# A change to a kernel

A Trainium2 kernel in raw Bass. Each change is traced through the code before it is run; then its result is given, and at the end why.

## The inputs

From the reference program:

~~~python
D_MODEL = 2048
BATCH = 1
SEQ = 1024
DEPTH = 1
CHUNK = 64
N_MEM = 256
EPS = 1e-6
A_HEADS = 16
A_KV_HEADS = 2
A_HEAD_DIM = 64
WINDOW = 128
WINDOW_CHUNKS = WINDOW // CHUNK
A_WIDTH = A_HEADS * A_HEAD_DIM
B_HEADS = 4
B_HEAD_DIM = 128
B_WIDTH = B_HEADS * B_HEAD_DIM
IDX_HEADS = 4
IDX_DIM = 64
TOPK_MAX = 256
Q_BLOCK = 128
C_HEADS = 4
C_HEAD_DIM = 128
C_WIDTH = C_HEADS * C_HEAD_DIM
MIX_WIDTH = A_WIDTH + B_WIDTH + C_WIDTH
N_BUCKETS = 32
MAX_DISTANCE = 1024
N_BIAS_HEADS = A_HEADS + B_HEADS
SPLIT_SIZES = (A_WIDTH, A_KV_HEADS * A_HEAD_DIM, A_KV_HEADS * A_HEAD_DIM,
               B_WIDTH, B_WIDTH, B_WIDTH,
               IDX_HEADS * IDX_DIM, IDX_DIM, IDX_HEADS,
               C_WIDTH, MIX_WIDTH)
IN_WIDTH = sum(SPLIT_SIZES)
kernel_name = "hybrid_chunk_causal_swa_dsa_memory_block"
_drawn_inputs = setup_inputs
def setup_inputs(seed: int = 0) -> dict:
    key = jax.random.key(seed)
    ks = jax.random.split(key, 10)
    f32 = jnp.float32
    x = jax.random.normal(ks[0], (BATCH, SEQ, D_MODEL), f32)
    mem = jax.random.normal(ks[1], (BATCH, N_MEM, D_MODEL), f32)
    g_norm = 1.0 + 0.01 * jax.random.normal(ks[2], (DEPTH, D_MODEL), f32)
    w_in = jax.random.normal(ks[3], (DEPTH, D_MODEL, IN_WIDTH), f32) * D_MODEL ** -0.5
    sinks = jax.random.normal(ks[4], (DEPTH, A_HEADS), f32)
    rel_bias = 0.5 * jax.random.normal(ks[5], (N_BUCKETS, N_BIAS_HEADS), f32)
    g_mem = 1.0 + 0.01 * jax.random.normal(ks[6], (DEPTH, D_MODEL), f32)
    w_mem_kv = jax.random.normal(ks[7], (DEPTH, D_MODEL, 2 * C_WIDTH), f32) * D_MODEL ** -0.5
    w_out = jax.random.normal(ks[8], (DEPTH, MIX_WIDTH, D_MODEL), f32) * MIX_WIDTH ** -0.5
    g_final = 1.0 + 0.01 * jax.random.normal(ks[9], (D_MODEL,), f32)
    return {"x": x, "mem": mem, "g_norm": g_norm, "w_in": w_in, "sinks": sinks,
            "rel_bias": rel_bias, "g_mem": g_mem, "w_mem_kv": w_mem_kv,
            "w_out": w_out, "g_final": g_final}
def setup_inputs(seed=0):
    import zlib
    import numpy as np
    out = dict(_drawn_inputs(seed))
    spreads = {}
    factors = {'g_norm': 8.0, 'sinks': 8.0, 'g_mem': 8.0, 'g_final': 5.571}
    for name, (base, spread) in spreads.items():
        noise = np.random.default_rng([zlib.crc32(name.encode()), seed]).standard_normal(out[name].shape)
        drawn = base * np.exp(spread * noise) if base else spread * noise
        out[name] = __import__('jax').numpy.asarray(drawn.astype(out[name].dtype))
    for name, factor in factors.items():
        out[name] = (out[name] * factor).astype(out[name].dtype)
    return out
~~~

## The kernel

This version passes the check below. Parts that the changes do not touch are left out, as marked.

~~~python
import math
from contextlib import ExitStack
import concourse.bass as bass
from concourse import mybir
F32 = mybir.dt.float32
F32R = mybir.dt.float32r
BF16 = mybir.dt.bfloat16
ALU = mybir.AluOpType
ACT = mybir.ActivationFunctionType
AX = mybir.AxisListType
P = 128
SEQ, D = 1024, 2048
KT = D // P
NB = SEQ // P
NMEM = 256
EPS = 1e-6
CHUNK = 64
TOPK = 256
ROUNDS = TOPK // 8
NBUCKET, MAXDIST = 32, 1024
AH, BH, CH = 16, 4, 4
A_SCALE = 64 ** -0.5
BC_SCALE = 128 ** -0.5
MASKED = -3.0e38
TAKEN = -3.3e38
BELOW_MASKED = -3.2e38
C_AQ, C_AK, C_AV = 0, 1024, 1152
C_BQ, C_BK, C_BV = 1280, 1792, 2304
C_IQ, C_IK = 2816, 3072
C_CQ, C_GATE = 3140, 3652
IKW = 68
MEM_TILES = 8
T_AK, T_AV, T_IQ, T_IK, T_Q0 = 8, 9, 10, 12, 13
T_LOOP = 14
T_B = T_LOOP + 24
T_BHEAD = T_B + 2
T_ALL = T_BHEAD + 13
N_OUT = 4 * T_ALL
B_POS = [0, 3, 6, 10, 14, 18, 22, 26]
B_LAST = [0, 2, 4, 6, 9, 12, 15, 18]
def bucket_edges():
    half, exact = NBUCKET // 2, NBUCKET // 4
    def bucket(rel):
        n = abs(rel)
        if n < exact:
            b = n
        else:
            b = min(half - 1, exact + int(math.log(n / exact) / math.log(MAXDIST / exact) * (half - exact)))
        return b + (half if rel > 0 else 0)
    out, first = [], -(SEQ - 1)
    for rel in range(-(SEQ - 1) + 1, P + 1):
        if rel == P or bucket(rel) != bucket(first):
            out.append((first, rel, bucket(first)))
            first = rel
    return out
def mix_tile(m):
    return m + 12 if m < 4 else m - 4
class Semaphores:
    def __init__(self, sem):
        self.const_loaded = sem("const_loaded")
        self.rb_loaded = sem("rb_loaded")
        self.rb_scaled = sem("rb_scaled")
        self.v_built = sem("v_built")
        self.va_stored = sem("va_stored")
        self.vb_stored = sem("vb_stored")
# ... lines 66 to 71 left out
        self.zeroed = sem("zeroed")
        self.mem_loaded0 = sem("mem_loaded0")
        self.mem_loaded1 = sem("mem_loaded1")
        self.g_loaded = sem("g_loaded")
        self.sq_done = sem("sq_done")
        self.ms_done = sem("ms_done")
        self.rt_done = sem("rt_done")
        self.rstd_done = sem("rstd_done")
        self.normed = sem("normed")
        self.turned = sem("turned")
        self.tr_hi = sem("tr_hi")
        self.tr_lo = sem("tr_lo")
        self.w_high = sem("w_high")
        self.w_low = sem("w_low")
        self.w_used = sem("w_used")
        self.pg_free = sem("pg_free")
        self.pq_free = sem("pq_free")
        self.stage_ready = sem("stage_ready")
        self.v_turned = sem("v_turned")
# ... lines 91 to 101 left out
        self.isc_done = sem("isc_done")
        self.isc_st0 = sem("isc_st0")
        self.isc_st1 = sem("isc_st1")
        self.mask_done = sem("mask_done")
# ... lines 106 to 113 left out
        self.sink_ready = sem("sink_ready")
# ... lines 115 to 118 left out
        self.neg_ready = sem("neg_ready")
        self.probs_ready = sem("probs_ready")
# ... lines 121 to 145 left out
def hybrid_layer(nc, x, mem, g_norm, w_in, sinks, rel_bias, g_mem, w_mem_kv, w_out, g_final, out):
    ctx = ExitStack()
    with ctx:
        def dram(name, shape, dt=F32):
            return nc.dram_tensor(name, shape, dt, kind="Internal").ap()
        VA_LEN, VB_LEN = 384, 1152
# ... lines 152 to 161 left out
        def at(name, shape, dt, offset):
            return nc.alloc_sbuf_tensor_at(name, shape, dt, offset=offset)
        def take(nbytes):
            end[0] += nbytes
            return end[0] - nbytes
        KB = 1024
        R1 = take(128 * KB)
        hn_hi = at("hn_hi", [P, KT, SEQ], F32R, R1)
        hn_lo = at("hn_lo", [P, KT, SEQ], F32R, R1 + 64 * KB)
        mem_raw = at("mem_raw", [P, 2, D], F32, R1 + 96 * KB)
        gmem_b = at("gmem_b", [P, D], F32, R1 + 112 * KB)
# ... lines 173 to 178 left out
        R3 = take(32 * KB)
        memT_hi = at("memT_hi", [P, KT, NMEM], F32R, R3)
        memT_lo = at("memT_lo", [P, KT, NMEM], F32R, R3 + 16 * KB)
        SA = at("SA", [P, 3, 2, 257], F32, R3)
        SB = at("SB", [P, 2, SEQ], F32, R3)
        acc = at("acc", [P, 2, SEQ], F32, R3)
        av_stage = at("av_stage", [P, SEQ], F32, R3)
        PT = at("PT", [P, SEQ], F32, R3 + 8 * KB)
        relu_s = at("relu_s", [P, 2, SEQ], F32, R3 + 8 * KB)
        W = at("W", [P, SEQ], F32, R3 + 12 * KB)
# ... lines 189 to 198 left out
        x_raw = at("x_raw", [P, 2, D], F32, R4)
# ... lines 200 to 205 left out
        biasB = at("biasB", [P, SEQ], F32, R4 + 12 * KB)
        x_res = at("x_res", [P, 4, 512], F32, R4)
        R5 = take(16 * KB)
        VA = at("VA", [AH, VA_LEN], F32, R5)
        VB = at("VB", [BH, VB_LEN], F32, R5 + 2 * KB)
        mk = at("mk", [P, CH, NMEM], F32, R5)
        bk0 = at("bk0", [P, SEQ], F32, R5)
        mv = at("mv", [P, 2, CH, P], F32, R5 + 4 * KB)
        kz1 = at("kz1", [P, 2, SEQ], F32, R5)
        bv0 = at("bv0", [P, NB, P], F32, R5 + 4 * KB)
        gx_b = at("gx_b", [P, D], F32, R5 + 8 * KB)
# ... lines 217 to 220 left out
        R6 = take(6 * KB)
        biasA = at("biasA", [P, 2, 256], F32, R6 + 2 * KB)
        maskB = at("maskB", [P, 2, SEQ], BF16, R6)
        mask_s = at("mask_s", [P, SEQ], BF16, R6 + 4 * KB)
        mv_stage = at("mv_stage", [P, NMEM], F32, R6)
        mk_now = at("mk_now", [P, NMEM], F32, R6)
        mv_now = at("mv_now", [P, 2, P], F32, R6 + KB)
        sq_junk = at("sq_junk", [P, D], BF16, R6)
        ident = at("ident", [P, P], F32, take(512))
        sinks8 = at("sinks8", [P, AH], F32, take(64))
# ... lines 231 to 242 left out
        ssum = at("ssum", [P, 4], F32, take(32))
        ms = at("ms", [P, 4], F32, take(32))
        masked = at("masked", [CHUNK, CHUNK], F32, take(256))
        rbA = at("rbA", [AH, NBUCKET], F32, R5 + 7 * KB)
        rbB = at("rbB", [BH, NBUCKET], F32, R5 + 7 * KB + 128)
        assert end[0] <= nc.sbuf_usable_end, (end[0], nc.sbuf_usable_end)
        def pb(name):
            return ctx.enter_context(nc.psum_tensor(name, [P, 2, 512], F32))
        PG, PQ, L, TO = pb("PG"), pb("PQ"), pb("L"), pb("TO")
        PROJ = (PG, PQ)
        T, O = TO[:, 0, :], TO[:, 1, :]
        bank = [t[:, i, :] for t in (PG, PQ, L, TO) for i in range(2)]
        def wide(t):
            return t[:, :, :].rearrange("p a b -> p (a b)")
        s = Semaphores(lambda n: ctx.enter_context(nc.semaphore(n)))
        w_loaded = [ctx.enter_context(nc.semaphore(f"w_loaded{i}")) for i in range(4)]
        x_loaded = [ctx.enter_context(nc.semaphore(f"x_loaded{i}")) for i in range(2)]
        xres_loaded = [ctx.enter_context(nc.semaphore(f"xres_loaded{i}")) for i in range(4)]
        y_loaded = [ctx.enter_context(nc.semaphore(f"y_loaded{i}")) for i in range(15)]
        proj_free = (s.pg_free, s.pq_free)
        w_in_v = w_in[0].rearrange("(c k p) n -> c p k n", k=4, p=P)
        w_mem_v = w_mem_kv[0].rearrange("(c k p) n -> c p k n", k=4, p=P)
        x_v = x[0].rearrange("(t p) d -> t p d", p=P)
        mem_v = mem[0].rearrange("(t p) d -> t p d", p=P)
# ... lines 267 to 270 left out
        def _(sp):
            def chunk(n, c, src, k=4, width=P, first=False):
                if not first:
                    sp.wait_ge(s.w_low, n - 3)
                dst = w_raw[:, c, 0:512].rearrange("p (k n) -> p k n", k=k)[:, :, 0:width]
                sp.dma_start(dst, src).then_inc(w_loaded[c], 16)
            def tile(t, view, col, width=P, first=False):
                for c in range(4):
                    chunk(4 * t + c, c, view[c, :, :, bass.ds(col, width)], width=width, first=first)
            with nc.allow_non_contiguous_dma(reason="a few hundred elements"):
                sp.dma_start(rbA[:, :], rel_bias[:, 0:AH].rearrange("n h -> h n")).then_inc(s.rb_loaded, 16)
                sp.dma_start(rbB[:, :], rel_bias[:, AH:AH + BH].rearrange("n h -> h n")).then_inc(s.rb_loaded, 16)
            sp.dma_start(sinks8[:, :], sinks[0:1, :].to_broadcast([P, AH])).then_inc(s.const_loaded, 16)
            sp.dma_start(gmem_b[:, :], g_mem[0:1, :].to_broadcast([P, D])).then_inc(s.g_loaded, 16)
            sp.dma_start(mem_raw[:, 0, :], mem_v[0]).then_inc(s.mem_loaded0, 16)
            sp.dma_start(mem_raw[:, 1, :], mem_v[1]).then_inc(s.mem_loaded1, 16)
            sp.dma_start(gx_b[:, :], g_norm[0:1, :].to_broadcast([P, D])).then_inc(s.g_loaded, 16)
            for e in range(2):
                sp.dma_start(x_raw[:, e, :], x_v[e]).then_inc(x_loaded[e], 16)
            tile(0, w_mem_v, 0, first=True)
            sp.wait_ge(s.v_built, 1)
            sp.dma_start(va_dram, VA[:, :]).then_inc(s.va_stored, 16)
            sp.dma_start(vb_dram, VB[:, :]).then_inc(s.vb_stored, 16)
            sp.wait_ge(s.va_stored, 16)
            skew = bass.AP(va_dram.tensor, va_dram.offset + P - 1, [[VA_LEN, AH], [-1, P], [1, 256]])
            sp.dma_start(ta_dram, skew).then_inc(s.ta_built, 16)
            sp.wait_ge(s.vb_stored, 16)
            skew = bass.AP(vb_dram.tensor, vb_dram.offset + P - 1, [[VB_LEN, BH], [-1, P], [1, SEQ]])
            sp.dma_start(tb_dram, skew).then_inc(s.tb_built, 16)
            with sp.Fori(0, NB // 2 - 1) as i:
                for e in range(2):
                    sp.wait_ge(s.turned, 8 + 8 * i + 4 * e + 4)
                    sp.dma_start(x_raw[:, e, :], x_v[2 * i + 2 + e]).then_inc(x_loaded[e], 16)
            sp.wait_ge(s.ta_built, 16)
            sp.wait_ge(s.ta_fill, 1)
            neg_src = masked[:, :].rearrange("p (o k) -> p o k", o=1).to_broadcast([CHUNK, AH, CHUNK])
            ta_w = ta_dram.rearrange("h p k -> p h k")
            sp.dma_start(ta_w[0:CHUNK, :, 192:256], neg_src).then_inc(s.ta_done, 16)
            sp.dma_start(ta_w[CHUNK:P, :, 0:CHUNK], neg_src).then_inc(s.ta_done, 16)
            with sp.Fori(1, MEM_TILES) as t:
                tile(t, w_mem_v, t * P)
            tile(T_AK, w_in_v, C_AK)
            tile(T_AV, w_in_v, C_AV)
            tile(T_IQ, w_in_v, C_IQ)
            tile(T_IQ + 1, w_in_v, C_IQ + P)
            tile(T_IK, w_in_v, C_IK, width=IKW)
            tile(T_Q0, w_in_v, C_CQ)
            with sp.Fori(0, 3) as i:
# ... lines 319 to 465 left out
        def store_scores(act, b):
            act.wait_ge(s.isc_done, b - 1)
            w = isc_width[b - 2]
            act.dma_start(isc_dram[b - 2, :, 0:w], acc[:, b % 2, 0:w]).then_inc(isc_stored[b % 2], 16)
        @block.scalar
        def _(act):
            def norm_root(j, e, raw):
                act.activation(sq_junk[:, :], raw, ACT.Square, accum_out=ssq[:, e:e + 1]).then_inc(s.sq_done, 1)
                act.wait_ge(s.ms_done, j + 1)
                act.activation(rms[:, e:e + 1], ms[:, e:e + 1], ACT.Sqrt).then_inc(s.rt_done, 1)
            def norm_high(j, e, dst, col):
                for kg in range(4):
                    act.wait_ge(s.turned, 4 * j + kg + 1)
                    act.activation(dst[:, 4 * kg:4 * kg + 4, bass.ds(col, P)],
                                   bank[4 * e + kg].rearrange("p (k t) -> p k t", k=4), ACT.Copy).then_inc(s.tr_hi, 1)
            act.wait_ge(s.mem_loaded0, 16)
            norm_root(0, 0, mem_raw[:, 0, :])
            act.wait_ge(s.mem_loaded1, 16)
            norm_root(1, 1, mem_raw[:, 1, :])
            norm_high(0, 0, memT_hi, 0)
            act.wait_ge(x_loaded[0], 16)
            norm_root(2, 0, x_raw[:, 0, :])
            norm_high(1, 1, memT_hi, P)
            with act.Fori(0, 3) as i:
                act.wait_ge(x_loaded[1], 16 * i + 16)
                norm_root(2 * i + 3, 1, x_raw[:, 1, :])
                norm_high(2 * i + 2, 0, hn_hi, 2 * P * i)
                act.wait_ge(x_loaded[0], 16 * i + 32)
                norm_root(2 * i + 4, 0, x_raw[:, 0, :])
                norm_high(2 * i + 3, 1, hn_hi, 2 * P * i + P)
            act.wait_ge(x_loaded[1], 64)
            norm_root(9, 1, x_raw[:, 1, :])
            norm_high(8, 0, hn_hi, 6 * P)
            norm_high(9, 1, hn_hi, 7 * P)
            def high(t, c, first=False):
                act.wait_ge(w_loaded[c], 16 * t + 16)
                if not first:
                    act.wait_ge(s.w_used, 4 * t + c - 3)
                act.activation(w_hi[:, c, :], w_raw[:, c, :], ACT.Copy).then_inc(s.w_high, 1)
            def highs_ahead(t, c):
                if c == 0:
                    high(t, 3)
                else:
                    high(t + 1, c - 1)
            for c in range(3):
                high(0, c, first=True)
            def tile_highs(t):
                for c in range(4):
                    if isinstance(t, int) and t == 0 and c == 0:
                        high(0, 3, first=True)
                    else:
                        highs_ahead(t, c)
            for t in range(CH):
                tile_highs(t)
                if t == 0:
                    act.wait_ge(s.va_stored, 16)
                    act.wait_ge(s.vb_stored, 16)
                act.wait_ge(s.w_used, 4 * t + 4)
                act.activation(mk[:, t, :], PROJ[t % 2][:, 0, 0:NMEM], ACT.Copy).then_inc(proj_free[t % 2], 1)
            with act.Fori(0, 2) as i:
                for e in range(2):
                    tile_highs(4 + 2 * i + e)
                    act.wait_ge(s.w_used, 4 * (5 + 2 * i + e))
                    act.activation(mv_stage[:, :], PROJ[e][:, 0, 0:NMEM], ACT.Copy).then_inc(s.stage_ready, 1)
                    act.wait_ge(s.v_turned, 2 * i + e + 1)
                    act.activation(mv[:, :, bass.ds(2 * i + e, 1), :].rearrange("p k o d -> p k (o d)"),
                                   PROJ[e][:, 0, 0:NMEM].rearrange("p (k d) -> p k d", k=2), ACT.Copy)\
                       .then_inc(proj_free[e], 1)
            def values(t, stage, dst, count):
                p = PROJ[t % 2]
                act.wait_ge(s.w_used, 4 * t + 4)
                act.activation(stage[:, :], wide(p), ACT.Copy).then_inc(s.stage_ready, 1)
                act.wait_ge(s.v_turned, count)
                act.activation(dst[:, :, :].rearrange("p k d -> p (k d)"), wide(p), ACT.Copy)\
                   .then_inc(proj_free[t % 2], 1)
            tile_highs(T_AK)
            act.wait_ge(s.w_used, 4 * T_AK + 4)
            act.activation(kz[0:CHUNK, 0, :], wide(PG)[0:CHUNK, :], ACT.Copy)
            act.activation(ak[:, :], wide(PG), ACT.Copy).then_inc(s.pg_free, 1)
# ... lines 545 to 553 left out
            tile_highs(T_IK)
            act.wait_ge(s.w_used, 4 * T_IK + 4)
            act.activation(ikz[0:CHUNK, 0, :], wide(PG)[0:CHUNK, :], ACT.Copy).then_inc(s.ikz_copied, 1)
            act.activation(iwT[CHUNK:IKW, :], wide(PG)[CHUNK:IKW, :], ACT.Copy).then_inc(s.pg_free, 1)
            act.wait_ge(s.ikz_copied, 1)
            act.dma_start(ikz[CHUNK:P, 1, :], ikz[0:CHUNK, 0, :]).then_inc(s.ikz_moved, 16)
            act.wait_ge(s.iw_turned, 1)
# ... lines 561 to 573 left out
            store_scores(act, 7)
            act.wait_ge(s.w_used, 4 * T_Q0 + 4)
            act.activation(q0[:, :], wide(PQ), ACT.Copy).then_inc(s.pq_free, 1)
            act.wait_ge(s.isc_st0, 48)
            act.wait_ge(s.isc_st1, 48)
            def gate_exp(m, t):
                act.wait_ge(s.w_used, 4 * t + 4)
                act.activation(sg[:, :], wide(PG), ACT.Exp, scale=-1.0).then_inc(s.gate_exp, 1)
# ... lines 582 to 610 left out
            def mix(m, kind, pair=None, width=0, first=False):
                for slot in range(17):
# ... lines 613 to 619 left out
                        turned_probs(8 * m + slot - 4, slot - 4, kind)
                    if 5 <= slot <= 12:
                        head_out(8 * m + slot - 5, slot - 5)
                    if 1 <= slot <= 8:
                        probs(8 * m + slot - 1, slot - 1, kind)
                    if slot == 1 and pair is not None:
                        act.wait_ge(s.mask_done, pair + 1)
                        act.dma_start(mask_dram[pair, :, 0:width], mask_s[:, 0:width]).then_inc(s.mask_stored, 16)
                        act.dma_start(W[:, 0:width], isc_dram[pair, :, 0:width]).then_inc(s.W_loaded, 16)
                    if slot % 2 == 0 and slot < 16:
# ... lines 630 to 753 left out
        def _(dve):
            def carry():
                dve.memset(pace[:, :], 0.0)
            dve.memset(masked[:, :], MASKED).then_inc(s.ta_fill, 1)
            dve.wait_ge(s.rb_loaded, 32)
            dve.tensor_scalar(rbA[:, :], rbA[:, :], 1 / A_SCALE, None, ALU.mult)
            dve.tensor_scalar(rbB[:, :], rbB[:, :], 1 / BC_SCALE, None, ALU.mult).then_inc(s.rb_scaled, 1)
            dve.wait_ge(s.rb_scaled, 1)
            dve.memset(VA[:, VA_LEN - 1:VA_LEN], 0.0)
            dve.memset(VB[:, VB_LEN - 1:VB_LEN], 0.0)
            for first, last, r in bucket_edges():
                for V, rb, heads, zero in ((VA, rbA, AH, 255), (VB, rbB, BH, SEQ - 1)):
                    a, z = max(first + zero, 0), last + zero
                    if z > a:
                        ins = dve.tensor_copy(V[:, a:z], rb[:, r:r + 1].to_broadcast([heads, z - a]))
            ins.then_inc(s.v_built, 1)
            dve.memset(mask_s[CHUNK:P, :], 0.0)
            dve.memset(mask_s[0:CHUNK, 0:64], 0.0)
            dve.memset(mask_s[0:CHUNK, 64:128], MASKED)
            dve.memset(mask_s[0:CHUNK, 128:320], 0.0)
            dve.memset(mask_s[0:CHUNK, 320:384], MASKED)
            dve.memset(mask_s[0:CHUNK, 384:SEQ], 0.0).then_inc(s.mask_done, 1)
            def normed(j, e, raw, g):
                dve.wait_ge(s.sq_done, j + 1)
                dve.tensor_scalar(ms[:, e:e + 1], ssq[:, e:e + 1], 1.0 / D, EPS, ALU.mult, ALU.add)\
                   .then_inc(s.ms_done, 1)
                dve.wait_ge(s.rt_done, j + 1)
                dve.reciprocal(rstd[:, e:e + 1], rms[:, e:e + 1]).then_inc(s.rstd_done, 1)
                refine(slice(e, e + 1), 4 * j)
                dve.scalar_tensor_tensor(out=raw, in0=raw, scalar=rstd[:, e:e + 1], in1=g, op0=ALU.mult,
                                         op1=ALU.mult).then_inc(s.normed, 1)
# ... lines 785 to 793 left out
                dve.scalar_tensor_tensor(out=rstd[:, cols], in0=rfix[:, cols], scalar=1.5, in1=rstd[:, cols],
                                         op0=ALU.add, op1=ALU.mult).then_inc(s.rstd_done, 1)
                dve.wait_ge(s.rstd_done, done + 4)
            def norm_low(j, e, hi, lo, col):
                for kg in range(4):
                    dve.wait_ge(s.tr_hi, 4 * j + kg + 1)
                    dve.tensor_tensor(lo[:, 4 * kg:4 * kg + 4, bass.ds(col, P)],
                                      bank[4 * e + kg].rearrange("p (k t) -> p k t", k=4),
                                      hi[:, 4 * kg:4 * kg + 4, bass.ds(col, P)].bitcast(F32), ALU.subtract)\
                       .then_inc(s.tr_lo, 1)
            dve.wait_ge(s.g_loaded, 32)
            normed(0, 0, mem_raw[:, 0, :], gmem_b[:, :])
            normed(1, 1, mem_raw[:, 1, :], gmem_b[:, :])
            norm_low(0, 0, memT_hi, memT_lo, 0)
            normed(2, 0, x_raw[:, 0, :], gx_b[:, :])
            norm_low(1, 1, memT_hi, memT_lo, P)
            with dve.Fori(0, 3) as i:
                normed(2 * i + 3, 1, x_raw[:, 1, :], gx_b[:, :])
                norm_low(2 * i + 2, 0, hn_hi, hn_lo, 2 * P * i)
                normed(2 * i + 4, 0, x_raw[:, 0, :], gx_b[:, :])
                norm_low(2 * i + 3, 1, hn_hi, hn_lo, 2 * P * i + P)
            normed(9, 1, x_raw[:, 1, :], gx_b[:, :])
            norm_low(8, 0, hn_hi, hn_lo, 6 * P)
            norm_low(9, 1, hn_hi, hn_lo, 7 * P)
            dve.wait_ge(s.const_loaded, 16)
            dve.tensor_scalar(sinks8[:, :], sinks8[:, :], 1 / A_SCALE, None, ALU.mult).then_inc(s.sink_ready, 1)
            dve.wait_ge(s.turned, 40)
            dve.memset(kz[CHUNK:P, 0, :], 0.0)
            dve.memset(kz[0:CHUNK, 1, :], 0.0).then_inc(s.zeroed, 1)
            dve.wait_ge(s.w_used, 4 * MEM_TILES)
            dve.memset(ikz[CHUNK:P, 0, :], 0.0)
            dve.memset(ikz[0:CHUNK, 1, :], 0.0).then_inc(s.zeroed, 1)
            dve.wait_ge(s.iw_turned, 1)
            dve.tensor_scalar(iw[:, :, :].rearrange("p b h -> p (b h)"), T[:, 0:4 * NB], 0.5, None, ALU.mult)\
               .then_inc(s.iw_ready, 1)
            dve.wait_ge(s.iw_ready, 1)
# ... lines 830 to 852 left out
            def choose(pair, n, width):
                if n == 0:
                    dve.wait_ge(s.W_loaded, 16 * pair + 16)
                else:
                    dve.wait_ge(s.top_out, 32 * pair + n)
                carry()
                dve.max(top8[:, :], W[:, 0:width]).then_inc(s.top_max, 1)
                dve.wait_ge(s.top_max, 32 * pair + n + 1)
                carry()
                dve.match_replace(W[:, 0:width], top8[:, :], W[:, 0:width], TAKEN).then_inc(s.top_out, 1)
                if n == ROUNDS - 1:
                    dve.wait_ge(s.top_out, 32 * pair + ROUNDS)
                    dve.wait_ge(s.mask_stored, 16 * pair + 16)
                    dve.tensor_scalar(mask_s[:, 0:width], W[:, 0:width], BELOW_MASKED, MASKED, ALU.is_gt, ALU.mult)\
                       .then_inc(s.mask_done, 1)
            ROUNDS_AT = [[max(0, slot - 2) for slot in range(17)]]
            ROUNDS_AT.append([13 + slot + sum(slot > x for x in (5, 7, 11)) for slot in range(17)])
            ROUNDS_AT[0][16] = 13
            ROUNDS_AT[0] = [min(n, 13) for n in ROUNDS_AT[0]]
            assert ROUNDS_AT[0][16] == ROUNDS_AT[1][0] and ROUNDS_AT[1][16] == ROUNDS
            def negated(g, b, n, scale):
                dve.wait_ge(s.S_max, g + 1)
                dve.tensor_scalar(neg[:, b, 0:n], mx[:, b, 0:n], -scale, None, ALU.mult).then_inc(s.neg_ready, 1)
# ... lines 876 to 892 left out
            def reciprocals(g, b, n):
                dve.wait_ge(s.probs_ready, g + 1)
                dve.reciprocal(rec[:, b, 0:n], den[:, b, 0:n]).then_inc(s.recip_ready, 1)
# ... lines 896 to 907 left out
            def mix(m, kind, pair, second, width):
# ... lines 909 to 912 left out
                for slot in range(16):
                    if slot < 8:
                        maxima(m, slot, kind)
                    for n in range(ROUNDS_AT[second][slot], ROUNDS_AT[second][slot + 1]):
                        choose(pair, n, width)
                    if 1 <= slot <= 8:
                        reciprocals(8 * m + slot - 1, slot - 1, 2 if kind == "A" else 1)
                    if 9 <= slot <= 12:
# ... lines 921 to 988 left out
        def _(pe):
            def turn(u, b, srcs, inc):
                for i, src in enumerate(srcs):
                    last = pe.transpose(b[:, P * i:P * i + P], src, ident[:, :])
                last.then_inc(inc, 1)
            def norm_turn(j, e, raw, first=False):
                pe.wait_ge(s.normed, j + 1)
                for kg in range(4):
                    if not first:
                        pe.wait_ge(s.tr_lo, 4 * j + kg - 7)
                    turn(0, bank[4 * e + kg], [raw[:, P * (4 * kg + i):P * (4 * kg + i) + P] for i in range(4)], s.turned)
            pe.wait_ge(s.ident_ready, 1)
            norm_turn(0, 0, mem_raw[:, 0, :], first=True)
            norm_turn(1, 1, mem_raw[:, 1, :], first=True)
            with pe.Fori(1, 5) as i:
                norm_turn(2 * i, 0, x_raw[:, 0, :])
                norm_turn(2 * i + 1, 1, x_raw[:, 1, :])
            pe.wait_ge(s.tr_lo, 40)
            def three(dst, hi, lo, rhs_hi, rhs_lo, start, stop):
                for d, r in zip(dst, rhs_hi):
                    pe.matmul(d, hi, r, start=start, stop=False)
                for d, r in zip(dst, rhs_lo):
                    pe.matmul(d, hi, r, start=False, stop=False)
                for d, r in zip(dst, rhs_hi):
                    last = pe.matmul(d, lo, r, start=False, stop=stop)
                return last
# ... lines 1015 to 1017 left out
            def mem_tile(t, e, half_t):
                begin(t, e, half_t)
                for c in range(4):
                    pe.wait_ge(s.w_low, 4 * t + c + 1)
                    for i in range(4):
                        k = 4 * c + i
                        last = three([PROJ[e][:, 0, 0:NMEM]], w_hi[:, c, P * i:P * i + P], w_lo[:, c, P * i:P * i + P],
                                     [memT_hi[:, k, :]], [memT_lo[:, k, :]], k == 0, k == 15)
                    last.then_inc(s.w_used, 1)
# ... lines 1027 to 1040 left out
            def turn_values(e, stage, count, n=NB):
                pe.wait_ge(s.stage_ready, count)
                p = wide(PROJ[e])
                for i in range(n):
                    last = pe.transpose(p[:, P * i:P * i + P], stage[:, P * i:P * i + P], ident[:, :])
                last.then_inc(s.v_turned, 1)
            for t in range(CH):
                mem_tile(t, t % 2, t // 2)
            with pe.Fori(2, 4) as i:
                for e in range(2):
                    mem_tile(2 * i + e, e, i)
                    turn_values(e, mv_stage, 2 * i + e - 3, n=2)
            for t in (T_AK, T_AV, T_IQ, T_IQ + 1):
                for j in range(8):
                    slot_of(t, t % 2, t // 2, j)
                if t == T_AV:
                    turn_values(1, av_stage, 5)
            for j in range(8):
                slot_of(T_IK, 0, T_IK // 2, j, width=P)
# ... lines 1060 to 1223 left out
_INS = ["x", "mem", "g_norm", "w_in", "sinks", "rel_bias", "g_mem", "w_mem_kv", "w_out", "g_final"]
_OUTS = [((1, SEQ, D), "float32")]
def kernel(**inputs):
# ... lines 1227 to 1232 left out
    for name in _INS:
        a = _np.ascontiguousarray(inputs[name])
        arrays[f"in_{name}_dram"] = a
        args.append(nc.dram_tensor(f"in_{name}_dram", a.shape, _mybir.dt.from_np(a.dtype), kind="ExternalInput").ap())
    for i, (shape, dtype) in enumerate(_OUTS):
        dt = _mybir.dt.from_np(_np.dtype(dtype))
        args.append(nc.dram_tensor(f"out_{i}_dram", shape, dt, kind="ExternalOutput").ap())
# ... lines 1240 to 1244 left out
~~~

## The check

Each version is built for the chip and then run in the instruction-level simulator with its race detector on. The run must end, and the outputs must be finite and agree with the reference within bounds. A version can fail by a data race, a semaphore race, a deadlock, NaN or inf, wrong values, a read of memory that it has not written, or a refusal by the build. The simulator fills memory that was never written with NaN and refuses most reads of bytes that still belong to an earlier tile.

## Change 1, to the kernel above

~~~diff
--- before.py
+++ after.py
@@ -72,7 +72,8 @@
         self.zeroed = sem("zeroed")
         self.mem_loaded0 = sem("mem_loaded0")
         self.mem_loaded1 = sem("mem_loaded1")
-        self.g_loaded = sem("g_loaded")
+        self.gm_loaded = sem("gm_loaded")
+        self.gx_loaded = sem("gx_loaded")
         self.sq_done = sem("sq_done")
         self.ms_done = sem("ms_done")
         self.rt_done = sem("rt_done")
@@ -182,6 +183,10 @@
         SA = at("SA", [P, 3, 2, 257], F32, R3)
         SB = at("SB", [P, 2, SEQ], F32, R3)
         acc = at("acc", [P, 2, SEQ], F32, R3)
+        VA = at("VA", [AH, VA_LEN], F32, R3 + 4 * KB)
+        rbA = at("rbA", [AH, NBUCKET], F32, R3 + 6 * KB)
+        rbB = at("rbB", [BH, NBUCKET], F32, R3 + 6 * KB + 128)
+        VB = at("VB", [BH, VB_LEN], F32, R3 + 8 * KB)
         av_stage = at("av_stage", [P, SEQ], F32, R3)
         PT = at("PT", [P, SEQ], F32, R3 + 8 * KB)
         relu_s = at("relu_s", [P, 2, SEQ], F32, R3 + 8 * KB)
@@ -206,8 +211,6 @@
         biasB = at("biasB", [P, SEQ], F32, R4 + 12 * KB)
         x_res = at("x_res", [P, 4, 512], F32, R4)
         R5 = take(16 * KB)
-        VA = at("VA", [AH, VA_LEN], F32, R5)
-        VB = at("VB", [BH, VB_LEN], F32, R5 + 2 * KB)
         mk = at("mk", [P, CH, NMEM], F32, R5)
         bk0 = at("bk0", [P, SEQ], F32, R5)
         mv = at("mv", [P, 2, CH, P], F32, R5 + 4 * KB)
@@ -222,7 +225,7 @@
         biasA = at("biasA", [P, 2, 256], F32, R6 + 2 * KB)
         maskB = at("maskB", [P, 2, SEQ], BF16, R6)
         mask_s = at("mask_s", [P, SEQ], BF16, R6 + 4 * KB)
-        mv_stage = at("mv_stage", [P, NMEM], F32, R6)
+        mv_stage = at("mv_stage", [P, NMEM], F32, R6 + 4 * KB)
         mk_now = at("mk_now", [P, NMEM], F32, R6)
         mv_now = at("mv_now", [P, 2, P], F32, R6 + KB)
         sq_junk = at("sq_junk", [P, D], BF16, R6)
@@ -243,8 +246,6 @@
         ssum = at("ssum", [P, 4], F32, take(32))
         ms = at("ms", [P, 4], F32, take(32))
         masked = at("masked", [CHUNK, CHUNK], F32, take(256))
-        rbA = at("rbA", [AH, NBUCKET], F32, R5 + 7 * KB)
-        rbB = at("rbB", [BH, NBUCKET], F32, R5 + 7 * KB + 128)
         assert end[0] <= nc.sbuf_usable_end, (end[0], nc.sbuf_usable_end)
         def pb(name):
             return ctx.enter_context(nc.psum_tensor(name, [P, 2, 512], F32))
@@ -252,6 +253,8 @@
         PROJ = (PG, PQ)
         T, O = TO[:, 0, :], TO[:, 1, :]
         bank = [t[:, i, :] for t in (PG, PQ, L, TO) for i in range(2)]
+        def norm_bank(j, kg):
+            return bank[kg] if isinstance(j, int) and j == 0 else bank[4 + kg]
         def wide(t):
             return t[:, :, :].rearrange("p a b -> p (a b)")
         s = Semaphores(lambda n: ctx.enter_context(nc.semaphore(n)))
@@ -277,42 +280,43 @@
             def tile(t, view, col, width=P, first=False):
                 for c in range(4):
                     chunk(4 * t + c, c, view[c, :, :, bass.ds(col, width)], width=width, first=first)
+            sp.dma_start(mem_raw[:, 0, :], mem_v[0]).then_inc(s.mem_loaded0, 16)
+            sp.dma_start(gmem_b[:, :], g_mem[0:1, :].to_broadcast([P, D])).then_inc(s.gm_loaded, 16)
+            sp.dma_start(mem_raw[:, 1, :], mem_v[1]).then_inc(s.mem_loaded1, 16)
+            sp.dma_start(x_raw[:, 0, :], x_v[0]).then_inc(x_loaded[0], 16)
+            sp.dma_start(gx_b[:, :], g_norm[0:1, :].to_broadcast([P, D])).then_inc(s.gx_loaded, 16)
+            tile(0, w_mem_v, 0, first=True)
+            sp.dma_start(x_raw[:, 1, :], x_v[1]).then_inc(x_loaded[1], 16)
+            with sp.Fori(0, NB // 2 - 1) as i:
+                for e in range(2):
+                    sp.wait_ge(s.turned, 8 + 8 * i + 4 * e + 4)
+                    sp.dma_start(x_raw[:, e, :], x_v[2 * i + 2 + e]).then_inc(x_loaded[e], 16)
+                    tile(2 * i + 1 + e, w_mem_v, (2 * i + 1 + e) * P)
+            tile(7, w_mem_v, 7 * P)
+            tile(T_AK, w_in_v, C_AK)
+            sp.wait_ge(s.w_used, 4 * MEM_TILES)
             with nc.allow_non_contiguous_dma(reason="a few hundred elements"):
                 sp.dma_start(rbA[:, :], rel_bias[:, 0:AH].rearrange("n h -> h n")).then_inc(s.rb_loaded, 16)
                 sp.dma_start(rbB[:, :], rel_bias[:, AH:AH + BH].rearrange("n h -> h n")).then_inc(s.rb_loaded, 16)
             sp.dma_start(sinks8[:, :], sinks[0:1, :].to_broadcast([P, AH])).then_inc(s.const_loaded, 16)
-            sp.dma_start(gmem_b[:, :], g_mem[0:1, :].to_broadcast([P, D])).then_inc(s.g_loaded, 16)
-            sp.dma_start(mem_raw[:, 0, :], mem_v[0]).then_inc(s.mem_loaded0, 16)
-            sp.dma_start(mem_raw[:, 1, :], mem_v[1]).then_inc(s.mem_loaded1, 16)
-            sp.dma_start(gx_b[:, :], g_norm[0:1, :].to_broadcast([P, D])).then_inc(s.g_loaded, 16)
-            for e in range(2):
-                sp.dma_start(x_raw[:, e, :], x_v[e]).then_inc(x_loaded[e], 16)
-            tile(0, w_mem_v, 0, first=True)
+            tile(T_AV, w_in_v, C_AV)
             sp.wait_ge(s.v_built, 1)
             sp.dma_start(va_dram, VA[:, :]).then_inc(s.va_stored, 16)
             sp.dma_start(vb_dram, VB[:, :]).then_inc(s.vb_stored, 16)
+            tile(T_IQ, w_in_v, C_IQ)
             sp.wait_ge(s.va_stored, 16)
             skew = bass.AP(va_dram.tensor, va_dram.offset + P - 1, [[VA_LEN, AH], [-1, P], [1, 256]])
             sp.dma_start(ta_dram, skew).then_inc(s.ta_built, 16)
             sp.wait_ge(s.vb_stored, 16)
             skew = bass.AP(vb_dram.tensor, vb_dram.offset + P - 1, [[VB_LEN, BH], [-1, P], [1, SEQ]])
             sp.dma_start(tb_dram, skew).then_inc(s.tb_built, 16)
-            with sp.Fori(0, NB // 2 - 1) as i:
-                for e in range(2):
-                    sp.wait_ge(s.turned, 8 + 8 * i + 4 * e + 4)
-                    sp.dma_start(x_raw[:, e, :], x_v[2 * i + 2 + e]).then_inc(x_loaded[e], 16)
+            tile(T_IQ + 1, w_in_v, C_IQ + P)
             sp.wait_ge(s.ta_built, 16)
             sp.wait_ge(s.ta_fill, 1)
             neg_src = masked[:, :].rearrange("p (o k) -> p o k", o=1).to_broadcast([CHUNK, AH, CHUNK])
             ta_w = ta_dram.rearrange("h p k -> p h k")
             sp.dma_start(ta_w[0:CHUNK, :, 192:256], neg_src).then_inc(s.ta_done, 16)
             sp.dma_start(ta_w[CHUNK:P, :, 0:CHUNK], neg_src).then_inc(s.ta_done, 16)
-            with sp.Fori(1, MEM_TILES) as t:
-                tile(t, w_mem_v, t * P)
-            tile(T_AK, w_in_v, C_AK)
-            tile(T_AV, w_in_v, C_AV)
-            tile(T_IQ, w_in_v, C_IQ)
-            tile(T_IQ + 1, w_in_v, C_IQ + P)
             tile(T_IK, w_in_v, C_IK, width=IKW)
             tile(T_Q0, w_in_v, C_CQ)
             with sp.Fori(0, 3) as i:
@@ -473,30 +477,19 @@
                 act.activation(sq_junk[:, :], raw, ACT.Square, accum_out=ssq[:, e:e + 1]).then_inc(s.sq_done, 1)
                 act.wait_ge(s.ms_done, j + 1)
                 act.activation(rms[:, e:e + 1], ms[:, e:e + 1], ACT.Sqrt).then_inc(s.rt_done, 1)
-            def norm_high(j, e, dst, col):
+            def norm_high(j, dst, col):
                 for kg in range(4):
                     act.wait_ge(s.turned, 4 * j + kg + 1)
                     act.activation(dst[:, 4 * kg:4 * kg + 4, bass.ds(col, P)],
-                                   bank[4 * e + kg].rearrange("p (k t) -> p k t", k=4), ACT.Copy).then_inc(s.tr_hi, 1)
+                                   norm_bank(j, kg).rearrange("p (k t) -> p k t", k=4), ACT.Copy).then_inc(s.tr_hi, 1)
             act.wait_ge(s.mem_loaded0, 16)
             norm_root(0, 0, mem_raw[:, 0, :])
             act.wait_ge(s.mem_loaded1, 16)
             norm_root(1, 1, mem_raw[:, 1, :])
-            norm_high(0, 0, memT_hi, 0)
+            norm_high(0, memT_hi, 0)
             act.wait_ge(x_loaded[0], 16)
             norm_root(2, 0, x_raw[:, 0, :])
-            norm_high(1, 1, memT_hi, P)
-            with act.Fori(0, 3) as i:
-                act.wait_ge(x_loaded[1], 16 * i + 16)
-                norm_root(2 * i + 3, 1, x_raw[:, 1, :])
-                norm_high(2 * i + 2, 0, hn_hi, 2 * P * i)
-                act.wait_ge(x_loaded[0], 16 * i + 32)
-                norm_root(2 * i + 4, 0, x_raw[:, 0, :])
-                norm_high(2 * i + 3, 1, hn_hi, 2 * P * i + P)
-            act.wait_ge(x_loaded[1], 64)
-            norm_root(9, 1, x_raw[:, 1, :])
-            norm_high(8, 0, hn_hi, 6 * P)
-            norm_high(9, 1, hn_hi, 7 * P)
+            norm_high(1, memT_hi, P)
             def high(t, c, first=False):
                 act.wait_ge(w_loaded[c], 16 * t + 16)
                 if not first:
@@ -507,30 +500,38 @@
                     high(t, 3)
                 else:
                     high(t + 1, c - 1)
-            for c in range(3):
+            for c in range(4):
                 high(0, c, first=True)
-            def tile_highs(t):
+            def tile_highs(t, first=0):
+                for c in range(first, 4):
+                    highs_ahead(t, c)
+            def x_high(i, e, root=True):
+                if root:
+                    act.wait_ge(x_loaded[1 - e], 16 * i + 16 + 16 * e)
+                    norm_root(2 * i + 3 + e, 1 - e, x_raw[:, 1 - e, :])
+                norm_high(2 * i + 2 + e, hn_hi, 2 * P * i + P * e)
+            def next_highs(t):
                 for c in range(4):
-                    if isinstance(t, int) and t == 0 and c == 0:
-                        high(0, 3, first=True)
-                    else:
-                        highs_ahead(t, c)
-            for t in range(CH):
-                tile_highs(t)
-                if t == 0:
-                    act.wait_ge(s.va_stored, 16)
-                    act.wait_ge(s.vb_stored, 16)
-                act.wait_ge(s.w_used, 4 * t + 4)
-                act.activation(mk[:, t, :], PROJ[t % 2][:, 0, 0:NMEM], ACT.Copy).then_inc(proj_free[t % 2], 1)
+                    high(t + 1, c)
             with act.Fori(0, 2) as i:
                 for e in range(2):
-                    tile_highs(4 + 2 * i + e)
-                    act.wait_ge(s.w_used, 4 * (5 + 2 * i + e))
-                    act.activation(mv_stage[:, :], PROJ[e][:, 0, 0:NMEM], ACT.Copy).then_inc(s.stage_ready, 1)
-                    act.wait_ge(s.v_turned, 2 * i + e + 1)
-                    act.activation(mv[:, :, bass.ds(2 * i + e, 1), :].rearrange("p k o d -> p k (o d)"),
-                                   PROJ[e][:, 0, 0:NMEM].rearrange("p (k d) -> p k d", k=2), ACT.Copy)\
-                       .then_inc(proj_free[e], 1)
+                    t = 2 * i + e
+                    x_high(i, e)
+                    next_highs(t)
+                    act.wait_ge(s.w_used, 4 * t + 4)
+                    act.activation(mk[:, bass.ds(t, 1), :].rearrange("p o n -> p (o n)"), PROJ[e][:, 0, 0:NMEM],
+                                   ACT.Copy).then_inc(proj_free[e], 1)
+            def mem_value(t):
+                act.wait_ge(s.v_turned, t - 3)
+                act.activation(mv[:, :, t - 4, :], PROJ[t % 2][:, 0, 0:NMEM].rearrange("p (k d) -> p k d", k=2),
+                               ACT.Copy).then_inc(proj_free[t % 2], 1)
+            for t in range(4, MEM_TILES):
+                x_high(t // 2, t % 2, root=t < 7)
+                if t > 4:
+                    mem_value(t - 1)
+                next_highs(t)
+                act.wait_ge(s.w_used, 4 * t + 4)
+                act.activation(mv_stage[:, :], PROJ[t % 2][:, 0, 0:NMEM], ACT.Copy).then_inc(s.stage_ready, 1)
             def values(t, stage, dst, count):
                 p = PROJ[t % 2]
                 act.wait_ge(s.w_used, 4 * t + 4)
@@ -538,7 +539,9 @@
                 act.wait_ge(s.v_turned, count)
                 act.activation(dst[:, :, :].rearrange("p k d -> p (k d)"), wide(p), ACT.Copy)\
                    .then_inc(proj_free[t % 2], 1)
-            tile_highs(T_AK)
+            highs_ahead(T_AK, 1)
+            mem_value(7)
+            tile_highs(T_AK, 2)
             act.wait_ge(s.w_used, 4 * T_AK + 4)
             act.activation(kz[0:CHUNK, 0, :], wide(PG)[0:CHUNK, :], ACT.Copy)
             act.activation(ak[:, :], wide(PG), ACT.Copy).then_inc(s.pg_free, 1)
@@ -554,6 +557,7 @@
             tile_highs(T_IK)
             act.wait_ge(s.w_used, 4 * T_IK + 4)
             act.activation(ikz[0:CHUNK, 0, :], wide(PG)[0:CHUNK, :], ACT.Copy).then_inc(s.ikz_copied, 1)
+            act.wait_ge(s.vb_stored, 16)
             act.activation(iwT[CHUNK:IKW, :], wide(PG)[CHUNK:IKW, :], ACT.Copy).then_inc(s.pg_free, 1)
             act.wait_ge(s.ikz_copied, 1)
             act.dma_start(ikz[CHUNK:P, 1, :], ikz[0:CHUNK, 0, :]).then_inc(s.ikz_moved, 16)
@@ -574,8 +578,6 @@
             store_scores(act, 7)
             act.wait_ge(s.w_used, 4 * T_Q0 + 4)
             act.activation(q0[:, :], wide(PQ), ACT.Copy).then_inc(s.pq_free, 1)
-            act.wait_ge(s.isc_st0, 48)
-            act.wait_ge(s.isc_st1, 48)
             def gate_exp(m, t):
                 act.wait_ge(s.w_used, 4 * t + 4)
                 act.activation(sg[:, :], wide(PG), ACT.Exp, scale=-1.0).then_inc(s.gate_exp, 1)
@@ -623,6 +625,9 @@
                     if 1 <= slot <= 8:
                         probs(8 * m + slot - 1, slot - 1, kind)
                     if slot == 1 and pair is not None:
+                        if first:
+                            act.wait_ge(s.isc_st0, 48)
+                            act.wait_ge(s.isc_st1, 48)
                         act.wait_ge(s.mask_done, pair + 1)
                         act.dma_start(mask_dram[pair, :, 0:width], mask_s[:, 0:width]).then_inc(s.mask_stored, 16)
                         act.dma_start(W[:, 0:width], isc_dram[pair, :, 0:width]).then_inc(s.W_loaded, 16)
@@ -755,24 +760,6 @@
             def carry():
                 dve.memset(pace[:, :], 0.0)
             dve.memset(masked[:, :], MASKED).then_inc(s.ta_fill, 1)
-            dve.wait_ge(s.rb_loaded, 32)
-            dve.tensor_scalar(rbA[:, :], rbA[:, :], 1 / A_SCALE, None, ALU.mult)
-            dve.tensor_scalar(rbB[:, :], rbB[:, :], 1 / BC_SCALE, None, ALU.mult).then_inc(s.rb_scaled, 1)
-            dve.wait_ge(s.rb_scaled, 1)
-            dve.memset(VA[:, VA_LEN - 1:VA_LEN], 0.0)
-            dve.memset(VB[:, VB_LEN - 1:VB_LEN], 0.0)
-            for first, last, r in bucket_edges():
-                for V, rb, heads, zero in ((VA, rbA, AH, 255), (VB, rbB, BH, SEQ - 1)):
-                    a, z = max(first + zero, 0), last + zero
-                    if z > a:
-                        ins = dve.tensor_copy(V[:, a:z], rb[:, r:r + 1].to_broadcast([heads, z - a]))
-            ins.then_inc(s.v_built, 1)
-            dve.memset(mask_s[CHUNK:P, :], 0.0)
-            dve.memset(mask_s[0:CHUNK, 0:64], 0.0)
-            dve.memset(mask_s[0:CHUNK, 64:128], MASKED)
-            dve.memset(mask_s[0:CHUNK, 128:320], 0.0)
-            dve.memset(mask_s[0:CHUNK, 320:384], MASKED)
-            dve.memset(mask_s[0:CHUNK, 384:SEQ], 0.0).then_inc(s.mask_done, 1)
             def normed(j, e, raw, g):
                 dve.wait_ge(s.sq_done, j + 1)
                 dve.tensor_scalar(ms[:, e:e + 1], ssq[:, e:e + 1], 1.0 / D, EPS, ALU.mult, ALU.add)\
@@ -794,35 +781,56 @@
                 dve.scalar_tensor_tensor(out=rstd[:, cols], in0=rfix[:, cols], scalar=1.5, in1=rstd[:, cols],
                                          op0=ALU.add, op1=ALU.mult).then_inc(s.rstd_done, 1)
                 dve.wait_ge(s.rstd_done, done + 4)
-            def norm_low(j, e, hi, lo, col):
+            def norm_low(j, hi, lo, col):
                 for kg in range(4):
                     dve.wait_ge(s.tr_hi, 4 * j + kg + 1)
                     dve.tensor_tensor(lo[:, 4 * kg:4 * kg + 4, bass.ds(col, P)],
-                                      bank[4 * e + kg].rearrange("p (k t) -> p k t", k=4),
+                                      norm_bank(j, kg).rearrange("p (k t) -> p k t", k=4),
                                       hi[:, 4 * kg:4 * kg + 4, bass.ds(col, P)].bitcast(F32), ALU.subtract)\
                        .then_inc(s.tr_lo, 1)
-            dve.wait_ge(s.g_loaded, 32)
+            dve.wait_ge(s.gm_loaded, 16)
             normed(0, 0, mem_raw[:, 0, :], gmem_b[:, :])
             normed(1, 1, mem_raw[:, 1, :], gmem_b[:, :])
-            norm_low(0, 0, memT_hi, memT_lo, 0)
+            norm_low(0, memT_hi, memT_lo, 0)
+            dve.wait_ge(s.gx_loaded, 16)
             normed(2, 0, x_raw[:, 0, :], gx_b[:, :])
-            norm_low(1, 1, memT_hi, memT_lo, P)
+            norm_low(1, memT_hi, memT_lo, P)
             with dve.Fori(0, 3) as i:
                 normed(2 * i + 3, 1, x_raw[:, 1, :], gx_b[:, :])
-                norm_low(2 * i + 2, 0, hn_hi, hn_lo, 2 * P * i)
+                norm_low(2 * i + 2, hn_hi, hn_lo, 2 * P * i)
                 normed(2 * i + 4, 0, x_raw[:, 0, :], gx_b[:, :])
-                norm_low(2 * i + 3, 1, hn_hi, hn_lo, 2 * P * i + P)
+                norm_low(2 * i + 3, hn_hi, hn_lo, 2 * P * i + P)
             normed(9, 1, x_raw[:, 1, :], gx_b[:, :])
-            norm_low(8, 0, hn_hi, hn_lo, 6 * P)
-            norm_low(9, 1, hn_hi, hn_lo, 7 * P)
-            dve.wait_ge(s.const_loaded, 16)
-            dve.tensor_scalar(sinks8[:, :], sinks8[:, :], 1 / A_SCALE, None, ALU.mult).then_inc(s.sink_ready, 1)
+            norm_low(8, hn_hi, hn_lo, 6 * P)
+            norm_low(9, hn_hi, hn_lo, 7 * P)
             dve.wait_ge(s.turned, 40)
             dve.memset(kz[CHUNK:P, 0, :], 0.0)
             dve.memset(kz[0:CHUNK, 1, :], 0.0).then_inc(s.zeroed, 1)
             dve.wait_ge(s.w_used, 4 * MEM_TILES)
             dve.memset(ikz[CHUNK:P, 0, :], 0.0)
             dve.memset(ikz[0:CHUNK, 1, :], 0.0).then_inc(s.zeroed, 1)
+            dve.wait_ge(s.const_loaded, 16)
+            dve.tensor_scalar(sinks8[:, :], sinks8[:, :], 1 / A_SCALE, None, ALU.mult).then_inc(s.sink_ready, 1)
+            dve.wait_ge(s.rb_loaded, 32)
+            dve.tensor_scalar(rbA[:, :], rbA[:, :], 1 / A_SCALE, None, ALU.mult)
+            dve.tensor_scalar(rbB[:, :], rbB[:, :], 1 / BC_SCALE, None, ALU.mult).then_inc(s.rb_scaled, 1)
+            dve.wait_ge(s.rb_scaled, 1)
+            dve.memset(VA[:, VA_LEN - 1:VA_LEN], 0.0)
+            dve.memset(VB[:, VB_LEN - 1:VB_LEN], 0.0)
+            for first, last, r in bucket_edges():
+                for V, rb, heads, zero in ((VA, rbA, AH, 255), (VB, rbB, BH, SEQ - 1)):
+                    a, z = max(first + zero, 0), last + zero
+                    if z > a:
+                        ins = dve.tensor_copy(V[:, a:z], rb[:, r:r + 1].to_broadcast([heads, z - a]))
+            ins.then_inc(s.v_built, 1)
+            dve.wait_ge(s.v_turned, 4)
+            dve.memset(mask_s[CHUNK:P, :], 0.0)
+            dve.memset(mask_s[0:CHUNK, 0:64], 0.0)
+            dve.memset(mask_s[0:CHUNK, 64:128], MASKED)
+            dve.memset(mask_s[0:CHUNK, 128:320], 0.0)
+            dve.memset(mask_s[0:CHUNK, 320:384], MASKED)
+            dve.memset(mask_s[0:CHUNK, 384:SEQ], 0.0).then_inc(s.mask_done, 1)
+            dve.wait_ge(s.va_stored, 16)
             dve.wait_ge(s.iw_turned, 1)
             dve.tensor_scalar(iw[:, :, :].rearrange("p b h -> p (b h)"), T[:, 0:4 * NB], 0.5, None, ALU.mult)\
                .then_inc(s.iw_ready, 1)
@@ -865,11 +873,8 @@
                     dve.wait_ge(s.mask_stored, 16 * pair + 16)
                     dve.tensor_scalar(mask_s[:, 0:width], W[:, 0:width], BELOW_MASKED, MASKED, ALU.is_gt, ALU.mult)\
                        .then_inc(s.mask_done, 1)
-            ROUNDS_AT = [[max(0, slot - 2) for slot in range(17)]]
-            ROUNDS_AT.append([13 + slot + sum(slot > x for x in (5, 7, 11)) for slot in range(17)])
-            ROUNDS_AT[0][16] = 13
-            ROUNDS_AT[0] = [min(n, 13) for n in ROUNDS_AT[0]]
-            assert ROUNDS_AT[0][16] == ROUNDS_AT[1][0] and ROUNDS_AT[1][16] == ROUNDS
+            ROUNDS_AT = ([0, 0] + [1] * 7 + [0] * 3 + [1, 2, 2, 2], [1] * 5 + [2, 1, 2, 1] + [0] * 3 + [1, 2, 2, 2])
+            assert sum(ROUNDS_AT[0]) + sum(ROUNDS_AT[1]) == ROUNDS
             def negated(g, b, n, scale):
                 dve.wait_ge(s.S_max, g + 1)
                 dve.tensor_scalar(neg[:, b, 0:n], mx[:, b, 0:n], -scale, None, ALU.mult).then_inc(s.neg_ready, 1)
@@ -913,8 +918,8 @@
                 for slot in range(16):
                     if slot < 8:
                         maxima(m, slot, kind)
-                    for n in range(ROUNDS_AT[second][slot], ROUNDS_AT[second][slot + 1]):
-                        choose(pair, n, width)
+                    for n in range(ROUNDS_AT[second][slot]):
+                        choose(pair, second * sum(ROUNDS_AT[0]) + sum(ROUNDS_AT[second][:slot]) + n, width)
                     if 1 <= slot <= 8:
                         reciprocals(8 * m + slot - 1, slot - 1, 2 if kind == "A" else 1)
                     if 9 <= slot <= 12:
@@ -991,19 +996,15 @@
                 for i, src in enumerate(srcs):
                     last = pe.transpose(b[:, P * i:P * i + P], src, ident[:, :])
                 last.then_inc(inc, 1)
-            def norm_turn(j, e, raw, first=False):
+            def norm_turn(j, raw):
                 pe.wait_ge(s.normed, j + 1)
                 for kg in range(4):
-                    if not first:
-                        pe.wait_ge(s.tr_lo, 4 * j + kg - 7)
-                    turn(0, bank[4 * e + kg], [raw[:, P * (4 * kg + i):P * (4 * kg + i) + P] for i in range(4)], s.turned)
+                    if not (isinstance(j, int) and j < 2):
+                        pe.wait_ge(s.tr_lo, 4 * j + kg - 3)
+                    turn(0, norm_bank(j, kg), [raw[:, P * (4 * kg + i):P * (4 * kg + i) + P] for i in range(4)], s.turned)
             pe.wait_ge(s.ident_ready, 1)
-            norm_turn(0, 0, mem_raw[:, 0, :], first=True)
-            norm_turn(1, 1, mem_raw[:, 1, :], first=True)
-            with pe.Fori(1, 5) as i:
-                norm_turn(2 * i, 0, x_raw[:, 0, :])
-                norm_turn(2 * i + 1, 1, x_raw[:, 1, :])
-            pe.wait_ge(s.tr_lo, 40)
+            norm_turn(0, mem_raw[:, 0, :])
+            norm_turn(1, mem_raw[:, 1, :])
             def three(dst, hi, lo, rhs_hi, rhs_lo, start, stop):
                 for d, r in zip(dst, rhs_hi):
                     pe.matmul(d, hi, r, start=start, stop=False)
@@ -1044,15 +1045,17 @@
                 for i in range(n):
                     last = pe.transpose(p[:, P * i:P * i + P], stage[:, P * i:P * i + P], ident[:, :])
                 last.then_inc(s.v_turned, 1)
-            for t in range(CH):
+            for t in range(MEM_TILES):
+                norm_turn(t + 2, x_raw[:, t % 2, :])
+                if t > 4:
+                    turn_values((t - 1) % 2, mv_stage, t - 4, n=2)
                 mem_tile(t, t % 2, t // 2)
-            with pe.Fori(2, 4) as i:
-                for e in range(2):
-                    mem_tile(2 * i + e, e, i)
-                    turn_values(e, mv_stage, 2 * i + e - 3, n=2)
+            pe.wait_ge(s.tr_lo, 40)
             for t in (T_AK, T_AV, T_IQ, T_IQ + 1):
                 for j in range(8):
                     slot_of(t, t % 2, t // 2, j)
+                    if t == T_AK and j == 1:
+                        turn_values(1, mv_stage, 4, n=2)
                 if t == T_AV:
                     turn_values(1, av_stage, 5)
             for j in range(8):
~~~

### Trace

1. The hunks, in order.
 - `g_loaded` splits into `gm_loaded` and `gx_loaded`.
 - VA, rbA, rbB and VB move from R5 to R3+4K, +6K, +6K+128 and +8K. `mv_stage` moves from R6 to R6+4K.
 - `norm_bank` puts j=0 in banks 0-3 and every later j in banks 4-7.
 - SP interleaves x loads with memory tiles. Bias tables are loaded after `w_used` 32.
 - ACT interleaves normalisation with memory tiles. `mem_value` is delayed one tile, a `vb_stored` wait is added, and the `isc_st0`/`isc_st1` waits move into `mix`.
 - DVE builds tables and the first mask after the norms. `ROUNDS_AT` becomes counts.
 - PE interleaves `norm_turn`, `turn_values` and `mem_tile`.

2. R3 bytes. VA is 384*4=1536: 4096-5632. rbA is 6144-6272, rbB 6272-6400, VB 8192-12800. These lie under `memT_hi` (0-16K), which PE reads through tile 7. SP waits `s.w_used, 4 * MEM_TILES` before the rb loads, and DVE writes VA and VB only after `rb_loaded` 32. Both therefore follow the last memT read. `av_stage` ends at 4096, exactly where VA starts.

3. Later tenants: `acc` at 0-8K and `relu_s` at 8-16K. ACT waits `vb_stored` before the `iwT` copy and the later ACT scoring work. DVE waits `va_stored` before scaling `iw`, which the scores need. rbA and rbB are last read before `v_built`, hence before the stores. The address of `iwT` is left out, as are the scoring lines. `ikz` has to live beside `acc` and `relu_s`, which occupy all of the first 16K, so it does not meet the tables.

4. R5: does `mk` still need the removed `va_stored`/`vb_stored` waits? Those guarded VA and VB in R5, which have left. `mk` 0-4K and `mv` 4-8K stay clear of `gx_b` at 8K.

5. R6: `sq_junk` is 2048*2=4096, R6 to R6+4K. Squares now run between memory tiles, and `mv_stage` at 4K-5K is disjoint. `mask_s` covers 4K-6K; its memsets wait `v_turned` 4, PE's last read of `mv_stage`.

6. PSUM at the start. j=0 uses PG and PQ, j=1 uses banks 4-7, so neither waits. j=2 waits `tr_lo` 5+kg; kg=0 needs 5, which is j=1's first low, the reader of bank 4. Since `norm_low` follows `tr_hi`, both readers are done. At kg=3 the value is 8: all memT columns are written and PG/PQ released before `mem_tile(0)`. j=9 waits 33..36, the lows of j=8. No bank is reused early.

7. x buffers. SP trip i=0,e=0 waits `turned` 12 (j=2 read from `x_raw[0]`), loads x2, then tile 1. ACT `x_high(0,1)` asks `x_loaded[0]` 32, that load. The last trip i=2,e=1 waits 32 (j=7), loads x7, tile 6. ACT t=6 asks `x_loaded[1]` 64: loads x1, x3, x5, x7. At t=7, `root=False` skips a nonexistent j=10, and `norm_high(9)` goes to column 896. `hn_lo` overlaps `mem_raw`, but its first write follows `tr_hi` 9 and so `turned` 9, after both memory turns.

8. Can the interleaving deadlock? `mem_tile(0)` needs highs 0..3, issued before ACT's loop. `next_highs(0)` needs `w_loaded` 32, from SP tile 1, which needs `turned` 12 (before `mem_tile(0)`) and `w_low` 1..4. `x_high(0,1)` needs `turned` 13, from PE after `mem_tile(0)`, with `normed` 4 from DVE after ACT's root of j=3. In a middle trip, t=5, PE turns j=7, waits `stage_ready` 1 from ACT's t=4 and turns PG; `mem_value(4)` raises `pg_free` to 3 for tile 6. At t=7 PE needs `normed` 10, whose square was at ACT t=6, then `stage_ready` 3; ACT waits `v_turned` 3. `next_highs(7)` asks `w_loaded` 144, from T_AK, which SP issues before its `w_used` 32 wait. Nothing cyclic appears in these printed lines. `begin` and `low` are left out.

9. Handover. ACT has done highs through tile 8. `highs_ahead(8,1)` is `high(9,0)`, followed by `mem_value(7)`, `high(9,1)`, `high(9,2)`, then T_AV's `high(9,3)`: none missing or doubled. `high(9,0)` needs SP's T_AV chunk 0, placed before the `v_built` wait. PE after j=1 needs `stage_ready` 4, which ACT gave earlier, so PE is not held by `high(9,0)`. `v_turned` reaches 4, and the later `values` still asks 5. Each staging write follows the previous `v_turned` wait.

10. DVE and SP tail. SP waits `v_built`. DVE before it needs `turned` 40, `w_used` 32, `const_loaded` 16 and `rb_loaded` 32, all issued earlier. `va_stored` and `vb_stored` follow. Each semaphore target counts whole DMAs: `rb_loaded` 32 for two, the split g semaphores 16 each, in keeping with the Trainium skill's rule on DMA engines that only the full increment means the data landed.

11. `ROUNDS_AT`. The first list has 2+7+3+4=16 entries, sum 14; the second 5+4+3+4=16, sum 18. Total 32. The second mix starts at n=14 and ends at 31. The first round is in slot 2, after ACT's slot 1 load of W.

12. Moved `isc_st` waits. Stores b=2..7 give three per parity, 48 each. W reads `isc_dram` in slot 1, directly after the moved waits, so that DRAM read is ordered on the first pass; later passes follow it. But `acc` 0-8K is shared with SA (6168 bytes) and SB, and the last stores read `acc`. Could SA be written before the moved wait? `probs(8 * m + slot - 1, ...)` precedes it in slot 1, and DVE's `maxima` runs in slot 0. The Trainium skill on DMA gives the completion semaphore as the ordering, so issue from ACT's own queue would not protect the source. Whether the first head writes SA there, or another wait covers it, lies in left-out `maxima`, `probs` and `logits`. In the old order `q0` was copied before the waits too, so PE's first logits did not visibly depend on them. This stays open, with no printed writer.

13. New operands: `mk[:, bass.ds(t, 1), :]` flattens to 256 columns; `mv[:, :, t - 4, :]` is [128,2,128], matching the source. Both are ACT reads of PSUM into SBUF, which is allowed.

14. Weighing. The banks, x buffers, tables and counts close on named lines. The riskiest new accesses are the tables in R3, closed by `sp.wait_ge(s.w_used, 4 * MEM_TILES)` and the two store waits. The one open possibility is a race between the last `acc` store and SA, which no printed line establishes. The forecast is a pass, with a data race as the alternative.

Verdict before the run: it passes the check (chance of passing: 66 in 100).

### Result

The version failed with a data race.

~~~text
RaceCondition: Single-core race (core 0)
WRITE(SA_60) without proper synchronization with prior op READ(acc_62) that updates isc_st0 to 48, but this WRITE only waited on isc_st0 >= 32. The prior op is SDMA packets on HWDGE queue of Activation (qActDynamicHW) engines 0,1,2,3,4,5,6,7,8,9,10,11,12,13,14,15 (#6 on engine 0).
Prior Instruction I-2014 : ACT DMACopy wait:S[isc_done]>=5 out=[dt.float32@isc_dram_set+524288:[[1024, 128], [1, 1024]]] in=[dt.float32@acc_62_set:[[2048, 128], [1, 1024]]] queue=qActDynamicHW mode=Copy oob_is_err=True cce_op=AluOpType.bypass single_packet=False ant_dge_precooked=True  update:S[isc_st0]+=16
Current Instruction I-2032 : ACT Activation wait:S[neg_ready]>=1 out=[dt.float32@SA_60_set:[[1542, 128], [1, 256]], dt.float32@den_111_set:[[16, 128], [1, 1]]] in=[dt.float32@L_set:[[1024, 128], [1, 256]], dt.float32@neg_110_set:[[16, 128], [1, 1]], 0.08838834764831845, 0] func=ActivationFunctionType.Exp  update:S[probs_ready]++1
~~~

## Trying a fix

Step 12 already found this fault. ACT's I-2032, a C head's exp into `SA`, waited only for `isc_st0` 32. I-2014, the b=6 store reading `acc[:, 0, :]`, raises it to 48. A repair must put both 48 waits before any `probs`; the old place does so without depending on `first`.

~~~diff
--- before.py
+++ after.py
@@ -579,4 +579,6 @@
             act.wait_ge(s.w_used, 4 * T_Q0 + 4)
             act.activation(q0[:, :], wide(PQ), ACT.Copy).then_inc(s.pq_free, 1)
+            act.wait_ge(s.isc_st0, 48)
+            act.wait_ge(s.isc_st1, 48)
             def gate_exp(m, t):
                 act.wait_ge(s.w_used, 4 * t + 4)
@@ -626,7 +628,4 @@
                         probs(8 * m + slot - 1, slot - 1, kind)
                     if slot == 1 and pair is not None:
-                        if first:
-                            act.wait_ge(s.isc_st0, 48)
-                            act.wait_ge(s.isc_st1, 48)
                         act.wait_ge(s.mask_done, pair + 1)
                         act.dma_start(mask_dram[pair, :, 0:width], mask_s[:, 0:width]).then_inc(s.mask_stored, 16)
~~~

ACT now passes 48 on both store semaphores before any `mix`, so the last reads of `acc` precede `SA`, and the `isc_dram` writes precede the load of W. Three stores per parity reach 48, all issued by `store_scores(act, 7)`, so the waits cannot block. No bytes or counts change. The remaining risk is a fault later in the mixes, for example in the new `ROUNDS_AT` order, that the early stop hid. A pass is clearly likelier. Chance of passing: 86 in 100.

The patched version passed the check.

The run confirms that the fault is gone and that the order the early stop hid passes too; the patched version was not run on a chip. The fault is cured with more order than needed: ACT's slot 0 again waits for the stores, which gives up the moved waits. "a C head's exp" rests on left-out calls: `BC_SCALE` serves B heads as well. The try's "must" is too strict for `isc_st1`: the reported write covers the first 1024 bytes of `SA`, while `acc[:, 1, :]` starts at byte 4096, so that wait is needed only before the first write that reaches those bytes. The same two waits just ahead of the `probs` call in slot 1 of the first mix would also order the reported pair. That place rests on left-out lines for any other early write in R3.

## Why change 1 failed

The Trainium skill on DMA gives the rule: only the full increment shows that a DMA has finished, and issue order on ACT's queue does not replace it. Before the change, the two `isc` waits after the `q0` copy stood ahead of every `mix`, so ACT reached no `probs` until all the stores had read `acc`. Change 1 put them in slot 1 after that slot's `probs` call, so the first exp into `SA` could run while the b=6 store still read `acc`.

A chip has the same unordered pair: a late store would put probabilities into `isc_dram`. How often it would be late is not run.

The trace in hindsight. Step 12 reached the exact pair, the last stores that read `acc` and a write of SA, and noted that `probs` precedes the waits, but left it "open, with no printed writer". The final step named "a race between the last `acc` store and SA" and still weighed it as a pass.

`probs` itself is left out, yet the printed code leaned heavily one way. `SA` is placed at R3 like `acc`, `probs` is an ACT step of slot 1 called with the same indices as DVE's `reciprocals`, which waits on `probs_ready`, and the deleted waits stood before any call of `mix`. Among the printed lines, only those two waits on ACT covered the last `acc` reads. The step's point about PE's first logits did not bear on this: ACT held the waits ahead of its own Exp. The patched version puts them back there and passes.

To carry over. When a wait on a DMA that reads a buffer is moved later on an engine, list every instruction that it now follows, and what other engines start on the signals of those instructions, and check whether any of them writes the buffer's bytes under any name. Issue order alone does not order a store issued by an engine before that engine's later compute writes.
